# A change to a kernel

A Trainium2 kernel in raw Bass. Each change is traced through the code before it is run; then its result is given, and at the end why.

## The inputs

From the reference program:

~~~python
D_MODEL = 2048
BATCH = 1
SEQ = 256
DEPTH = 2
CTX_LEN = 256
GRID_W = 64
N_EVEN = (DEPTH + 1) // 2
N_ODD = DEPTH // 2
ADA_CHUNKS = 6
NORM_EPS = 1e-6
A_WIDTH = D_MODEL // 2
A_HEAD_DIM = 64
A_HEADS = A_WIDTH // (2 * A_HEAD_DIM)
ROPE_BASE = 10000.0
Q_BLOCK = 128
B_WIDTH = D_MODEL - A_WIDTH
B_HEAD_DIM = 64
B_HEADS = B_WIDTH // B_HEAD_DIM
DECAY_LORA = 64
ICLR_LORA = 64
GATE_LORA = 160
GN_EPS = 64e-5
B_COLS = 3 * B_WIDTH + 2 * DECAY_LORA + 2 * ICLR_LORA + GATE_LORA
IN_COLS = 3 * A_WIDTH + B_COLS
CONV_WIDTH = 31
CONV_CH = D_MODEL
D_FF = 4 * D_MODEL
kernel_name = 'hybrid_diffattn_rwkv7_conformer_dit'
~~~

The reference program's inputs, by name, type and shape:

~~~text
x: float32 [1, 256, 2048]
c: float32 [1, 2048]
ctx: float32 [1, 256, 2048]
c_ctx: float32 [2048]
ada_w: float32 [2, 2048, 12288]
ada_b: float32 [2, 12288]
norm1_g: float32 [2, 2048]
norm2_g: float32 [2, 2048]
mlp_w1: float32 [2, 2048, 8192]
mlp_w2: float32 [2, 8192, 2048]
mix_in_w: float32 [1, 2048, 6560]
mix_out_w: float32 [1, 2048, 2048]
q_norm_g: float32 [1, 64]
k_norm_g: float32 [1, 64]
lambda_q1: float32 [1, 64]
lambda_k1: float32 [1, 64]
lambda_q2: float32 [1, 64]
lambda_k2: float32 [1, 64]
subln_g: float32 [1, 128]
shift_mu: float32 [1, 3488]
decay_w0: float32 [1, 2, 1024]
decay_up: float32 [1, 2, 64, 1024]
iclr_a0: float32 [1, 2, 1024]
iclr_up: float32 [1, 2, 64, 1024]
gate_up: float32 [1, 160, 1024]
k_k: float32 [1, 1024]
k_a: float32 [1, 1024]
r_k: float32 [1, 16, 64]
gn_w: float32 [1, 1024]
gn_b: float32 [1, 1024]
conv_pw1_w: float32 [1, 2048, 4096]
conv_pw1_b: float32 [1, 4096]
conv_dw_w: float32 [1, 31, 2048]
conv_dw_b: float32 [1, 2048]
conv_ln_g: float32 [1, 2048]
conv_ln_b: float32 [1, 2048]
conv_pw2_w: float32 [1, 2048, 2048]
conv_pw2_b: float32 [1, 2048]
~~~

## The kernel

This version passes the check below. Parts that the changes do not touch are left out, as marked.

~~~python
from contextlib import ExitStack
import itertools
import numpy as np
import concourse.bass as bass
from concourse import mybir
ALU = mybir.AluOpType
ACT = mybir.ActivationFunctionType
F32 = mybir.dt.float32
F32R = mybir.dt.float32r
AX_X = mybir.AxisListType.X
P = 128
D = 2048
KT = D // P
SEQ = 256
# ... lines 15 to 20 left out
HEADS = 8
# ... lines 22 to 28 left out
TAPS = 31
PADW = TAPS // 2
# ... lines 31 to 34 left out
LEVELS = 6
HB = P // 2
def shape_constants():
# ... lines 38 to 52 left out
    lev = []
# ... lines 54 to 74 left out
class Steps:
# ... lines 76 to 85 left out
    def link(self, ins):
        self.inc(ins)
        self.wait()
# ... lines 89 to 101 left out
C_HR, C_OR, C_OKA = 10, 13, 16
C_N = 17
PE_F = 7
# ... lines 105 to 115 left out
class Pass:
    def __init__(self, reg, off):
        self.reg, self.off = reg, off
    def n(self, per, c=0):
        return self.reg * per + (self.off * per + c)
    def ds(self, n, first=0):
        return bass.ds(self.reg * n + (self.off * n + first), n)
    def next(self):
        return Pass(self.reg, self.off + 1)
    def last(self):
        return Pass(self.reg, self.off - 1)
# ... lines 127 to 138 left out
        sb("bv", P, SEQ)
# ... lines 140 to 144 left out
        sb("th", P, 2, TOK)
# ... lines 146 to 152 left out
        sb("kd", P, 2, TOK)
# ... lines 154 to 197 left out
def build_trunk(nc, a, out):
    with ExitStack() as top:
        def sb(stack, name, shape, dt=F32):
            return stack.enter_context(nc.sbuf_tensor(name, shape, dt))
        def sem(name):
            return top.enter_context(nc.semaphore(name))
# ... lines 204 to 206 left out
        ps = top.enter_context(nc.psum_tensor("ps", [P, 8, NB], F32))
# ... lines 208 to 214 left out
        part = line[:, 2:4, :]
# ... lines 216 to 218 left out
        ident = sb(top, "ident_t", [P, P])
# ... lines 220 to 271 left out
        rw, at = rwkv_memory(nc)
# ... lines 273 to 296 left out
        COLS = P0_ROWS + P1_ROWS + 2 * 96
# ... lines 298 to 304 left out
        norm_std, norm_xn, tr_ps, tr_ts, tr_hi, tr_lo = (sem(n) for n in ("norm_std", "norm_xn", "tr_ps", "tr_ts", "tr_hi", "tr_lo"))
# ... lines 306 to 319 left out
        def send(sp, src, n, before, between=None):
# ... lines 321 to 370 left out
        def pe_product(pe, m, groups, before_chunk=None, bank_free=None):
            for c in range(NCH):
# ... lines 373 to 376 left out
                for g, (stationary, wc, x_hi, x_lo, dst, opens) in enumerate(groups):
                    if c == 0 and bank_free:
                        bank_free(g)
                    for kk in range(CHUNK):
# ... lines 381 to 387 left out
                        for i, (l, r) in enumerate(seq):
                            mm = pe.matmul(dst, l, r, start=(first and i == 0 and opens), stop=(last and i == 2),
                                           skip_group_check=True)
# ... lines 391 to 409 left out
        def pe_joined(pe, m, base, before_chunk=None, bank_free=None):
            for c in range(NCH):
# ... lines 412 to 415 left out
                for j in range(4):
                    if c == 0 and j == 0:
                        bank_free()
                    for kk in range(CHUNK):
                        k = c * CHUNK + kk
                        both = xa[:, k, :, :].rearrange("p a t -> p (a t)")
                        pe.matmul(ps[:, base + j, :], split_hi[:, c, kk, j * P:(j + 1) * P], both, start=(k == 0), stop=False,
                                  skip_group_check=True)
# ... lines 424 to 426 left out
        def pe_transposes(pe, n0, src, tiles):
            per = NB // (tiles * P)
            for i in range(KT // per):
# ... lines 430 to 432 left out
                for j in range(per):
                    for t in range(tiles):
                        k = i * per + j
                        o = (j * tiles + t) * P
                        tr = pe.transpose(ps[:, n % 4, o:o + P], src[:, t, k * P:(k + 1) * P], ident[:, :])
                tr.then_inc(tr_ps, 1)
        def pe_first_turns(pe, k0, k1):
            for k in range(k0, k1):
                if k >= 4:
                    pe.wait_ge(xt_ok, k - 3)
                for t in range(4):
                    tr = pe.transpose(ps[:, k % 4, t * P:(t + 1) * P], xn4[:, t, k * P:(k + 1) * P], ident[:, :])
# ... lines 445 to 449 left out
        def dve_first_columns(dve, steps, p):
            dve.wait_ge(col_ps, 2 * p + 2)
            for st in range(2):
                for o in (4 * p, 16 + 4 * p):
                    ins = nc.vector.tensor_tensor(mcol[:, 32 * st + o:32 * st + o + 4], ps[:, 6, COLS + 32 * st + o:COLS + 32 * st + o + 4],
# ... lines 455 to 467 left out
        def dve_first_modulate(dve, k0, k1):
            for k in range(k0, k1):
# ... lines 470 to 472 left out
                for n, sh in ((0, 32), (1, 0)):
                    ins = nc.vector.tensor_scalar(tmpa[:, k % 2, n * SEQ:(n + 1) * SEQ], xT[:, k, n * SEQ:(n + 1) * SEQ],
# ... lines 475 to 507 left out
        def act_squares(act, steps, k, count, tiles=range(2)):
# ... lines 509 to 524 left out
        def dve_modulate(dve, n0, col, hi, lo, behind_first):
            g, sh = col
            for c in range(NCH):
                for n in (n0 + 2 * c, n0 + 2 * c + 1):
# ... lines 529 to 531 left out
                    for seg in range(2):
                        k = 2 * (n - n0) + seg
                        ins = nc.vector.tensor_scalar(tmpa[:, n % 2, seg * SEQ:(seg + 1) * SEQ], ps[:, n % 4, seg * SEQ:(seg + 1) * SEQ],
# ... lines 535 to 548 left out
        def act_stats(act, q, x, xn, tiles):
            for t in range(tiles):
                ins = nc.scalar.activation(xn[:, t, :], x[:, t, :], ACT.Square, accum_out=small[:, t:t + 1])
# ... lines 552 to 555 left out
        def dve_scale(dve, q, steps, x, xn, tiles):
            dve.wait_ge(norm_std, q + 1)
            steps.link(nc.vector.reciprocal(small[:, 8:8 + tiles], small[:, 4:4 + tiles]))
            for t in range(tiles):
                ins = nc.vector.tensor_scalar(xn[:, t, :], x[:, t, :], small[:, 8 + t:9 + t], None, ALU.mult)
# ... lines 561 to 737 left out
        def lambda_sums(dve, steps):
# ... lines 739 to 743 left out
            steps.link(nc.vector.tensor_scalar(sub, sub, 1.0 - LAM_INIT, None, ALU.mult))
            nc.vector.memset(lam[:, 6:7], 0.0).then_inc(at_rp, 1)
        def lambda_difference(dve, steps):
            dve.wait_ge(at_lam, 1)
            steps.link(nc.vector.tensor_tensor(lam[:, 4:5], lam[:, 3:4], lam[:, 2:3], ALU.subtract))
            steps.link(nc.vector.tensor_scalar(lam[:, 5:6], lam[:, 4:5], -LAM_INIT, None, ALU.add))
        def col_of(name, i=0, n=1):
            if name in P0:
                return pcol[:, 0, P0[name] + i:P0[name] + i + n]
# ... lines 753 to 767 stand in the diff
        FIRST_PREP = dict(norm=2, a=[2, 7], z=[2, 7], cum=[7, 2, 7, 2])
        def prep_bank(x, kind, n=0):
            banks = (FIRST_PREP if x.off == 0 else PREP)[kind]
            return banks if kind == "norm" else banks[n]
        KEYB, VALB, SOLB = [5, 3], [6, 4], [5, 6, 3, 4]
        GB, SB, QB, OB = [7, 2], [5, 6], [3, 4], [0, 1]
        NST = NSTEP - 1
        ST, EN = [0, P], [P, 0]
        def place(d, j):
            return SCAN[d][j // 2], own_half((j + d) % 2)
        def scores_at(j):
            return rw["scl"][:, :, j - 4, :, :] if j >= 4 else rw["scc"][:, :, j, :, :]
        def strict_scores(b):
            return rw["scl" if b else "scc"][:, :, :, 0, :]
        flat = lambda n: rw[n][:, :, :, :].rearrange("p d c s -> p (d c s)")
        lora_in = flat("ep").rearrange("p (j s t) -> p j s t", j=2, s=2)
        gate_rows = flat("en")[:, 0:2 * (SEQ + 2)].rearrange("p (s t) -> p s t", s=2)
# ... lines 785 to 791 stand in the diff
                for j, r0 in ((1, AW), (2, 2 * AW)):
                    pool.dma_start(R[:, j, :, 1:SEQ + 1], rwkv_d[x.ds(P, r0), :].rearrange("p (s t) -> p s t", s=2)).then_inc(rws["in"], 16)
                pool.dma_start(R[:, 0, 1, 1:SEQ + 1], rwkv_d[x.ds(P), SEQ:TOK]).then_inc(rws["in"], 16)
                pool.dma_start(rw["wup"][0:HD, :, :], a["decay_up"][0].rearrange("d r n -> r d n")[:, :, x.ds(P)]).then_inc(rws["in"], 16)
                pool.dma_start(rw["aup"][:, :], a["iclr_up"][0].rearrange("d r n -> (d r) n")[:, x.ds(P)]).then_inc(rws["in"], 16)
                pool.dma_start(rw["wup"][HD:HD + 1, :, :], a["decay_w0"][:, :, x.ds(P)]).then_inc(rws["in"], 16)
            def load_gate_up(x):
                pool.wait_ge(rws["g_ps"], x.n(1, 1))
                steps.inc_now()
                pool.dma_start(rw["gup"][:, 0, :], a["gate_up"][0, 0:P, x.ds(P)]).then_inc(rws["gin"], 16)
                pool.dma_start(rw["gup"][0:32, 1, :], a["gate_up"][0, P:GATE, x.ds(P)]).then_inc(rws["gin"], 16)
# ... lines 803 to 805 left out
            W, G, T = rws, nc.gpsimd, rw["table"]
            pool.wait_ge(W["cst"], 64)
            t12, kd, o = rw["t12"], rw["kd"], rw["o"]
            bonus = t12[:, 1, 0:SEQ]
            two = lambda x: x.rearrange("p (s t) -> p s t", s=2)
            column = lambda x, c: T[:, x.off, c:c + 1]
            def normalised(x):
# ... lines 813 to 815 left out
                pool.wait_ge(W["bv"], x.n(1, 1))
                steps.link(G.tensor_tensor(mixed, mixed, bonus_val[x.off % 2], ALU.add))
            def gated(x):
                pool.wait_ge(W["gc"], x.n(1, 1))
                G.tensor_tensor(yT[:, HEADS + x.off, :], mixed, gate_val, ALU.mult).then_inc(W["y"], 1)
                pool.wait_ge(W["y"], x.n(1, 2))
            def chunk_decays(x):
                pool.wait_ge(W["prod"], x.n(2, 2))
                for c in range(3):
                    for d in range(2):
                        steps.inc(G.tensor_tensor(rw["pm"][:, d, c, 0:1], rw["ep"][:, d, SCAN[d][c], EN[d]:EN[d] + 1],
                                                  rw["en"][:, d, SCAN[d][c + 1], ST[d]:ST[d] + 1], ALU.mult))
            def bonus_rows(x):
                steps.link(G.tensor_tensor(bonus, kd[:, 0, SEQ:TOK], kd[:, 1, SEQ:TOK], ALU.add))
                steps.link(G.tensor_scalar(bonus, bonus, column(x, C_RK), None, ALU.mult))
                G.tensor_tensor(bonus, bonus, rw["r"][:, :], ALU.mult).then_inc(W["pr"], 1)
                pool.wait_ge(W["pr"], x.n(1, 1))
            def shifted(x, n, src, tmp, dst):
                steps.link(G.tensor_tensor(tmp, src[..., 0:SEQ], src[..., 2:SEQ + 2], ALU.add))
                steps.link(G.tensor_scalar(tmp, tmp, column(x, C_HR + n), None, ALU.mult))
                steps.link(G.tensor_scalar(dst, src[..., 1:SEQ + 1], column(x, C_OR + n), None, ALU.mult))
                return G.tensor_tensor(dst, dst, tmp, ALU.add)
            def shifted_rows(x):
                pool.wait_ge(W["in"], x.n(96, 96))
# ... lines 840 to 845 stand in the diff
                x = Pass(0, i)
                chunk_decays(x)
# ... lines 848 to 856 stand in the diff
                if i == HEADS - 2:
                    gate_bias(pool, 0, 2)
                    for g in range(4):
                        gate_part(pool, 0, 0, 2, g)
        def act_lora_loads(act):
            for j, r0 in enumerate((WL0, AL0)):
                act.dma_start(lora_in[:, j, :, 1:SEQ + 1], rwkv_d[r0:r0 + P, :].rearrange("p (s t) -> p s t", s=2)).then_inc(rws["lora"], 16)
            act.dma_start(gate_rows[:, 0, 1:SEQ + 1], rwkv_d[GL0:GL0 + P, SEQ:TOK]).then_inc(rws["lora"], 16)
            act.dma_start(gate_rows[0:32, 1, 1:SEQ + 1], rwkv_d[GL0 + P:GL0 + GATE, SEQ:TOK]).then_inc(rws["lora"], 16)
        def act_lora_squash(act):
            W = rws
            act.wait_ge(W["init"], 1)
            nc.scalar.activation(rw["th"][:, 0, :], rw["t12"][:, 0, :], ACT.Tanh).then_inc(W["cst2"], 1)
            act.wait_ge(W["cst2"], 1)
            act.dma_start(rw["th"][0:HD, 1, :], rw["th"][HD:P, 0, :]).then_inc(W["th"], 16)
# ... lines 872 to 874 left out
        def act_constant_loads(act):
            for n in ("tri", "blk", "smask", "lmask"):
# ... lines 877 to 883 left out
                act.dma_start(dst, src).then_inc(rws["cst"], 16)
        def rwkv_act(act, steps, attention):
            W, T = rws, rw["table"]
            four = lambda b: ps[:, b, :].rearrange("p (t s) -> p t s", t=4)
            def key_squares(x):
                act.wait_ge(W["k"], x.n(1, 1))
                nc.scalar.activation(rw["t12"][:, 0, :], rw["k"][:, :], ACT.Square, scale=T[:, x.off, C_KK:C_KK + 1]).then_inc(W["sq"], 1)
            def rates(x):
                for d in range(2):
                    act.wait_ge(W["a_ps"], x.n(2, d + 3))
                    nc.scalar.activation(rw["a"][:, d, :], ps[:, prep_bank(x, "a", d), :], ACT.Sigmoid,
                                         bias=T[:, x.off, C_A0 + d:C_A0 + d + 1]).then_inc(W["a"], 1)
# ... lines 896 to 902 left out
            def exponentials(x, ns):
                for n in ns:
                    d, pr = n // 2, n % 2
                    act.wait_ge(W["cum_ps"], x.n(4, n + 1))
# ... lines 907 to 910 left out
                    nc.scalar.activation(rw["en"][:, d, 2 * pr:2 * pr + 2, :], src, ACT.Exp, scale=C_DECAY).then_inc(W["cum"], 1)
            def turned(x):
                for n, dst in enumerate([rw["vt"][:, :, :], rw["kht"][:, 0, :, :], rw["bht"][:, 0, :, :],
                                         rw["kht"][:, 1, :, :], rw["bht"][:, 1, :, :]]):
                    act.wait_ge(W["tr_ps"], x.n(5, n + 1))
                    nc.scalar.activation(dst, four(TRB[n]), ACT.Copy, scale=-1.0 if n in (2, 4) else 1.0).then_inc(W["tr"], 1)
# ... lines 917 to 919 left out
            def deviation(x):
                act.wait_ge(W["epi_ps"], x.n(3, 3))
                if x.off < HEADS - 1:
                    act.wait_ge(W["bv"], x.next().n(1, 1))
                nc.scalar.activation(gn_std, ps[:, EPI, SEQ:TOK], ACT.Sqrt, scale=1.0 / HD, bias=epsc[:, 1:2]).then_inc(W["sqo"], 1)
            def gate_values(x):
# ... lines 926 to 936 stand in the diff
                                     ACT.Copy).then_inc(W["so"], 1)
            def value_inputs(x, b):
                act.wait_ge(W["so_ps"], x.n(8, 3 + b))
                nc.scalar.activation(rw["rx"][:, 4 * b:4 * b + 4, :, 0, :], ps[:, VALB[b], :].rearrange("p (j h k) -> p j h k", h=2, k=HD),
                                     ACT.Copy).then_inc(W["so"], 1)
            def solutions(x, p):
                act.wait_ge(W["so_ps"], x.n(8, 5 + p))
                nc.scalar.activation(rw["uw"][:, 2 * p:2 * p + 2, :, :, :].rearrange("p j h q k -> p (j h q k)"), ps[:, SOLB[p], :],
                                     ACT.Copy).then_inc(W["so"], 1)
            def transitions(x):
                act.wait_ge(W["gg_ps"], x.n(4, 4))
                for d in range(2):
                    nc.scalar.activation(rw["gg"][:, d, :, :], ps[:, GB[d], 0:(NST - 1) * HD].rearrange("p (j k) -> p j k", k=HD),
                                         ACT.Copy).then_inc(W["gg"], 1)
            def state(x, j):
                act.wait_ge(W["st_ps"], x.n(NST, j + 1))
                o = slice(j * HD, (j + 1) * HD)
                if j % 2 == 0:
                    nc.scalar.activation(rw["sp"][:, j, :, :], ps[:, SB[0]:SB[1] + 1, o], ACT.Copy).then_inc(W["sp"], 1)
                else:
                    act.wait_ge(W["pr"], x.n(1, 1))
                    for d in range(2):
                        ins = nc.scalar.activation(rw["sp"][:, j, d, :], ps[:, SB[d], o], ACT.Copy, scale=rw["pm"][:, d, j // 2, 0:1])
                    ins.then_inc(W["sp"], 1)
            def inverse(x, first, last):
# ... lines 962 to 965 left out
                if not last:
                    decays(x.next())
                for k in range(NT_DVE):
# ... lines 969 to 975 left out
                    elif k == 2:
                        value_inputs(x, 0)
                    elif k == 3:
                        value_inputs(x, 1)
                    if 4 <= k < 8 and not last:
# ... lines 981 to 988 stand in the diff
                    key_norm(x.next())
            def scan(x, last):
                for p in range(4):
                    solutions(x, p)
                transitions(x)
                for j in range(NST):
                    state(x, j)
                if not last:
                    turned(x.next())
# ... lines 998 to 1040 left out
        def dve_lora(dve, steps, part):
            W, V = rws, nc.vector
            R, T, cur = rw["rkv"], rw["table"], rw["cur"]
            two = lambda x: x.rearrange("p (s t) -> p s t", s=2)
            kd0 = rw["kd"][:, 0, :]
# ... lines 1046 to 1066 left out
        def rwkv_dve(dve, steps, attention):
# ... lines 1068 to 1070 left out
            two = lambda x: x.rearrange("p (s t) -> p s t", s=2)
            kd0 = rw["kd"][:, 0, :]
            t12 = rw["t12"]
            four = lambda x: x.rearrange("p (t s) -> p t s", t=4)
            EX, IN = [0, 1], [1, 0]
            kd1 = rw["kd"][:, 1, :]
# ... lines 1077 to 1102 left out
            def shift_value(x, part):
                if part == 0:
                    steps.wait()
                    shift_sum(two(kd1), R[:, 2, :, :])
                elif part == 1:
                    shift_half(two(kd1), 2)
                else:
                    shift_mix(two(rw["v"][:, :]), R[:, 2, :, :], two(kd1), 2).then_inc(W["v"], 1)
# ... lines 1111 to 1115 left out
                    steps.inc(V.tensor_scalar(rw["kd"][:, :, :], rw["a"][:, :, :], cur[:, C_KA:C_KA + 1], cur[:, C_OKA:C_OKA + 1], ALU.mult, ALU.add))
# ... lines 1117 to 1119 left out
                    steps.inc(V.tensor_tensor(rw["kd"][:, :, :], rw["kd"][:, :, :], kb, ALU.mult))
# ... lines 1121 to 1134 left out
            def scaled_keys(x, d):
                dve.wait_ge(W["cum"], x.n(4, 2 * d + 2))
# ... lines 1137 to 1140 left out
            def scaled_queries(x):
                for d in range(2):
                    ins = V.tensor_tensor(rw["kx"][:, d, 0:2, 0, :], two(rw["kk"][:, 0:SEQ]), rw["ep"][:, d, 0:2, EX[d]:EX[d] + P], ALU.mult)
                    if d == 0:
                        steps.link(ins)
                ins.then_inc(W["prod"], 1)
            def late_queries(x):
                for d in range(2):
# ... lines 1149 to 1152 left out
                    ins = V.tensor_tensor(rw["kx"][:, d, 2:4, 1, :], two(rw["r"][:, :]), ep[:, 2:4, IN[d]:IN[d] + P], ALU.mult)
                    if d == 0:
                        steps.inc(ins)
                ins.then_inc(W["prod"], 1)
            def mask_early(x):
                m = rw["smask"][:, :, 0:2 * HB].rearrange("p (o s) n -> p o s n", o=1).to_broadcast([P, 2, 2, 2 * HB])
                for h in range(2):
                    dve.wait_ge(W["sc_ps"], x.n(NSC, h + 1))
                    V.tensor_tensor(rw["scc"][:, h, :, :, :].rearrange("p (c s) q t -> p c s (q t)", s=2),
                                    ps[:, EARLY_SC[h], :].rearrange("p (c s n) -> p c s n", c=2, s=2), m, ALU.mult).then_inc(W["sc"], 1)
            def mask_late(x, c, h):
                g = 2 * c + h
                dve.wait_ge(W["sc_ps"], x.n(NSC, 2 + g + 1))
                V.tensor_tensor(rw["scl"][:, h, 2 * c:2 * c + 2, :, :].rearrange("p s q t -> p s (q t)"),
                                ps[:, LATE_SC[c][h], :].rearrange("p (s n) -> p s n", s=2), rw["smask"][:, :, :], ALU.mult).then_inc(W["sc"], 1)
            def masked(x, k):
                lev, b = k // 2, k % 2
                m = rw["lmask"][:, lev, :, :].rearrange("p (o s) t -> p o s t", o=1).to_broadcast([P, 4, 2, HB])
                out = rw["mb"][:, b, :, :].rearrange("p (n s) t -> p n s t", s=2)
                if lev == 0:
                    dve.wait_ge(W["sc"], x.n(NSC, 6 if b else 2))
                    steps.link(V.tensor_tensor(out, strict_scores(b).rearrange("p h (c s) t -> p (h c) s t", s=2), m, ALU.mult))
# ... lines 1175 to 1183 stand in the diff
                V.tensor_tensor(rw["tt"][:, b, :, :], ps[:, ZB[b], :].rearrange("p (j s) -> p j s", s=HB), eye, ALU.add).then_inc(W["tt"], 1)
            def centred(x):
                dve.wait_ge(W["epi_ps"], x.n(3, 2))
                dve.wait_ge(W["o"], x.n(4, 4))
                V.scalar_tensor_tensor(out=rw["o"][:, :], in0=ps[:, EPI, 0:SEQ], scalar=-1.0 / HD, in1=rw["o"][:, :],
                                       op0=ALU.mult, op1=ALU.add).then_inc(W["om"], 1)
# ... lines 1190 to 1195 left out
            def affine(x):
                steps.wait()
                steps.inc(V.tensor_scalar(mixed, mixed, T[:, x.off, C_GW:C_GW + 1], T[:, x.off, C_GB:C_GB + 1], ALU.mult, ALU.add))
            def with_bonus(x):
                steps.wait()
                dve.wait_ge(W["bv"], x.n(1, 1))
                steps.inc(V.tensor_tensor(mixed, mixed, bonus_val[x.off % 2], ALU.add))
            def gated(x):
                dve.wait_ge(W["g_ps"], x.n(1, 2))
                V.tensor_tensor(yT[:, HEADS + x.off, :], mixed, ps[:, EPI, 0:SEQ], ALU.mult).then_inc(W["y"], 1)
            def bonus_values(x):
                dve.wait_ge(W["epi_ps"], x.n(3, 1))
                V.tensor_tensor(bonus_val[x.off % 2], ps[:, EPI, 0:SEQ], rw["v"][:, SEQ:TOK], ALU.mult).then_inc(W["bv"], 1)
            def inverse(x, first, last):
                mask_early(x)
                masked(x, 0)
                if not first:
                    centred(x.last())
# ... lines 1214 to 1230 stand in the diff
                for r in range(2):
                    q = rw["kx"][:, :, 2:4, 1, own_half(r)]
                    V.tensor_tensor(q, ps[:, QB[r], 0:4 * HB].rearrange("p (d t s) -> p d t s", d=2, t=2), q, ALU.add).then_inc(W["o"], 1)
            def scan(x, first, last):
                if last:
                    group_scales(x, first)
                    late_corrections(x)
                    return
                n = x.next()
# ... lines 1240 to 1252 left out
            def outputs(x):
# ... lines 1254 to 1259 left out
                for h in range(2):
                    cross = lambda b: b.rearrange("p (t q s) -> p t q s", t=2, q=2)[:, :, 1 - h, :]
                    o = cross(rw["o"][own_half(h), :])
                    V.tensor_tensor(o, o, cross(ps[own_half(h), OB[1 - h], 0:SEQ]), ALU.add).then_inc(W["o"], 1)
# ... lines 1264 to 1308 left out
        def rwkv_pe(pe, attention):
# ... lines 1310 to 1335 left out
            def decay_sums(x, n):
# ... lines 1337 to 1351 left out
                mm.then_inc(W["cum_ps"], 1)
            def turn(x, n):
# ... lines 1354 to 1358 left out
                for t in range(4):
                    tile = R["v"][:, t * P:(t + 1) * P] if n == 0 else src[:, d, t, :]
                    tr = pe.transpose(ps[:, TRB[n], t * P:(t + 1) * P], tile, ident[:, :])
                tr.then_inc(W["tr_ps"], 1)
            def early_scores(x):
                pe.wait_ge(W["prod"], x.n(2, 1))
                pe.wait_ge(W["tr"], x.n(5, 2))
                for j in range(4):
                    for d in range(2):
                        t, q = place(d, j)
                        for h in range(2):
# ... lines 1370 to 1372 left out
                            if (j, d) == (3, 1):
                                mm.then_inc(W["sc_ps"], 1)
            def late_scores(x, c):
                if c == 0:
                    pe.wait_ge(W["prod"], x.n(2, 2))
                    pe.wait_ge(W["tr"], x.n(5, 5))
                else:
                    pe.wait_ge(W["sc"], x.n(NSC, 1))
                for s in range(2):
                    for d in range(2):
                        t, q = place(d, 4 + 2 * c + s)
                        for h in range(2):
# ... lines 1385 to 1388 left out
                            if (s, d) == (1, 1):
                                mm.then_inc(W["sc_ps"], 1)
            def opened(x, b, first, last):
                pe.wait_ge(W["sc"], x.n(NSC, 6 if b else 2))
                if not first:
                    pe.wait_ge(W["o"], x.last().n(4, 4))
                if b and not last:
                    pe.wait_ge(W["a"], x.next().n(2, 2))
# ... lines 1397 to 1423 stand in the diff
            def variance(x):
                pe.wait_ge(W["sqo"], x.n(2, 1))
                pe.matmul(ps[:, EPI, SEQ:TOK], R["blk"][:, :], R["t12"][:, 0, 0:SEQ], start=True, stop=True).then_inc(W["epi_ps"], 1)
            def gates(x):
                pe.wait_ge(W["gin"], x.n(32, 32))
                pe.wait_ge(W["sqo"], x.n(2, 1 if x.off < HEADS - 1 else 2))
# ... lines 1430 to 1436 left out
            def inverse(x, first, last):
                early_scores(x)
                if not last:
                    rates(x.next(), 0)
# ... lines 1441 to 1444 left out
                if not last:
                    rates(x.next(), 1)
                opened(x, 0, first, last)
                update(x, 0)
                if not first:
                    variance(x.last())
                if not last:
                    decays(x.next(), 0)
                opened(x, 1, first, last)
# ... lines 1454 to 1464 stand in the diff
                            gates(x.last())
                    elif k in (2, 3):
                        value_inputs(x, k - 2, last)
                    elif 4 <= k < 8 and not last:
                        decay_sums(x.next(), k - 4)
# ... lines 1470 to 1472 left out
                    elif k == 9 and not last:
                        key_norm(x.next())
                update(x, NS - 2)
                update(x, NS - 1)
            def turned_keys(x, s):
                for c in range(4):
                    for r in range(2):
                        d = (s + r) % 2
                        t, q = place(d, 2 * c + s)
                        mm = pe.matmul(ps[q, KEYB[s], c * P:(c + 1) * P], R["kx"][:, d, t, 0, q], ident[:, :], start=True, stop=True)
                mm.then_inc(W["so_ps"], 1)
            def value_inputs(x, b, last):
                if b and not last:
                    pe.wait_ge(W["lw"], x.next().n(2, 1))
                for j in range(4 * b, 4 * b + 4):
                    for h in range(2):
                        for d in range(2):
                            t, q = place(d, j)
# ... lines 1491 to 1499 stand in the diff
                    for h in range(2):
                        for d in range(2):
                            q = place(d, j)[1]
                            o = (2 * (j % 2) + h) * P
                            mm = pe.matmul(ps[q, SOLB[p], o:o + P], R["tt"][q, j // 4, 4 * h + j % 4, :],
                                           R["rx"][q, j, h, :, :].rearrange("p q k -> p (q k)"), start=True, stop=True)
                mm.then_inc(W["so_ps"], 1)
            def kept_states(x, d, last):
                if d == 0 and not last:
                    pe.wait_ge(W["lw"], x.next().n(2, 2))
                if d == 1:
                    pe.wait_ge(W["bv"], x.n(1, 1))
                    pe.wait_ge(W["sqo"], x.n(2))
                for h in range(2):
                    eyes = R["eye"][half(h), :].rearrange("p (o s) -> p o s", o=1).to_broadcast([HD, NST - 1, HD])
                    mm = pe.matmul(ps[half(h), GB[d], 0:(NST - 1) * HD].rearrange("p (j k) -> p j k", k=HD), ident[half(h), half(h)], eyes,
# ... lines 1516 to 1525 left out
            def additions(x, js):
                for j in js:
                    for part in range(2):
                        for h in range(2):
                            for d in range(2):
                                t, q = place(d, j)
                                l, r = ((R["kht"][q, d, t, half(h)], R["vt"][q, t, half(h)]), (R["bht"][q, d, t, half(h)], R["uw"][q, j, h, 0, :]))[part]
                                mm = pe.matmul(ps[half(h), SB[d], j * HD:(j + 1) * HD], l, r, start=(j == 0 and part == 0), stop=(part == 1),
                                               skip_group_check=True)
# ... lines 1535 to 1551 left out
            def output_columns(d, j, h, rows):
                t, q = place(d, j)
                o = (t - 2) * P + q.start
                return ps[half(h), OB[rows], o:o + HB]
            def state_outputs(x, j):
                for d in range(2):
                    t, q = place(d, j)
                    for h in range(2):
                        mm = pe.matmul(output_columns(d, j, h, h), R["sp"][half(h), j - 1, d, :], R["kx"][half(h), d, t, 1, q],
                                  start=False, stop=(j >= 6), skip_group_check=True)
                return mm
            def inner_outputs(x, j):
                for part in range(2):
                    for h in range(2):
                        for d in range(2):
                            t, q = place(d, j)
                            l, r = ((R["vt"][q, t, half(h)], 3), (R["uw"][q, j, h, 0, :], 2))[part]
                            rows = q.start // HB
# ... lines 1570 to 1576 stand in the diff
                    pe.wait_ge(W["nrm"], x.next().n(1, 1))
                solutions(x, 2)
                solutions(x, 3)
                pe.wait_ge(W["so"], x.n(8, 6))
                pe.wait_ge(W["gg_ps"], x.n(4, 2))
                additions(x, (0, 2))
                transitions(x, (1, 3))
                pe.wait_ge(W["so"], x.n(8, 8))
# ... lines 1585 to 1760 left out
        def act_rest(act, steps):
# ... lines 1762 to 1808 left out
            def tap_weights(f, taps):
                for t in taps:
                    ins = nc.scalar.activation(tap_weight(f, t), sel[:, :], ACT.Copy, scale=dwc[:, KT - PE_F + f, t:t + 1])
                    if t == TAPS - 1:
                        ins.then_inc(tap_w, 1)
            for n in range(8):
# ... lines 1815 to 1820 left out
                for j in range(4):
                    src = ps[:, 4 + 2 * (n % 2) + j // 2, (j % 2) * SEQ:(j % 2 + 1) * SEQ]
                    bias = col_of("pw1b", (n % 2) * KT + 4 * b + j)
                    if n % 2 == 0:
                        ins = nc.scalar.activation(quad(tmpa[:, :, :])[:, j, :], src, ACT.Identity, bias=bias)
                    else:
                        ins = nc.scalar.activation(gpad[:, 4 * b + j, PADW:PADW + SEQ], src, ACT.Sigmoid, bias=bias)
# ... lines 1828 to 1869 left out
        def dve_rest(dve, steps):
# ... lines 1871 to 1982 left out
            def tap(f, t):
                x, wt = gpad[:, f, t:t + SEQ], dwc[:, f, t:t + 1]
                if t == 0:
                    ins = V.tensor_scalar(cu[:, f, :], x, wt, col_of("dwb", f), ALU.mult, ALU.add)
                else:
                    dve.wait_ge(steps.sem, done[f])
                    ins = V.scalar_tensor_tensor(out=cu[:, f, :], in0=x, scalar=wt, in1=cu[:, f, :], op0=ALU.mult, op1=ALU.add)
# ... lines 1990 to 2055 left out
        def pe_rest(pe):
            stage_end(pe, 3)
            pe.wait_ge(rws["y"], HEADS + 1)
            def two(f):
                return lambda g: f() if g == 0 else None
# ... lines 2061 to 2142 left out
            def quarters_summed(f):
# ... lines 2144 to 2146 left out
                for r in range(4):
                    mm = pe.matmul(ps[32 * r:32 * r + 32, sum_bank(f), SEQ:2 * SEQ], sel[:, :], quarters[:, f % 2, r, :], start=True, stop=True,
                                   skip_group_check=True)
# ... lines 2150 to 2276 left out
        def _(act):
# ... lines 2278 to 2332 left out
            A = at
# ... lines 2334 to 2396 left out
        def _(dve):
# ... lines 2398 to 2457 left out
            A = at
# ... lines 2459 to 2489 left out
            def outputs(i):
# ... lines 2491 to 2494 left out
                for t in range(2):
                    ins = nc.vector.tensor_scalar(A["on"][:, t, :], ps[:, 5, t * P:(t + 1) * P], st[:, 48 + t:49 + t], None, ALU.mult)
# ... lines 2497 to 2530 left out
        def _(pe):
# ... lines 2532 to 2534 left out
            for q in range(ADA_A):
                for c in range(NCH):
                    pe_ada_chunk(pe, q, q, c, q % 2, q - 1 if q >= 2 else None)
                if q == 1:
# ... lines 2539 to 2544 left out
                    for k in range(KT):
                        tr = pe.transpose(ps[:, 7, k * TAPS:(k + 1) * TAPS], dwr[:, k * P:(k + 1) * P], ident[0:TAPS, 0:TAPS])
# ... lines 2547 to 2577 left out
            A = at
            def turned(i):
# ... lines 2580 to 2589 left out
                for t in range(4):
                    tr = pe.transpose(ps[:, 0, t * P:(t + 1) * P], k[:, t, :], ident[:, :])
                tr.then_inc(at_tp, 1)
                for t in range(2):
                    tr = pe.transpose(ps[:, 1, t * P:(t + 1) * P], q[:, t, :], ident[:, :])
# ... lines 2595 to 2605 left out
            def maps_turned(i):
                for t in range(2):
                    pe.wait_ge(at_p, i * 2 + (t + 1))
                    for k in range(4):
                        tr = pe.transpose(ps[:, k // 2, (k % 2) * SEQ + t * P:(k % 2) * SEQ + (t + 1) * P],
# ... lines 2611 to 2623 left out
            def outputs_turned(i):
                pe.wait_ge(at_on, i + 1)
                for t in range(2):
                    tr = pe.transpose(ps[:, 5, SEQ + t * P:SEQ + (t + 1) * P], A["on"][:, t, :], ident[:, :])
# ... lines 2628 to 2678 left out
~~~

## The check

Each version is built for the chip and then run in the instruction-level simulator with its race detector on. The run must end, and the outputs must be finite and agree with the reference within bounds. A version can fail by a data race, a semaphore race, a deadlock, NaN or inf, wrong values, a read of memory that it has not written, or a refusal by the build. The simulator fills memory that was never written with NaN and refuses most reads of bytes that still belong to an earlier tile.

## Change 1, to the kernel above

~~~diff
--- before.py
+++ after.py
@@ -753,15 +753,17 @@
             return pcol[:, 1, P1[name] + i:P1[name] + i + n]
         rws = {n: sem("rw_" + n) for n in (
             "cst", "cst2", "lora", "init", "in", "gin", "k", "sq", "nrm_ps", "nrm", "a_ps", "a", "z_ps", "lw",
-            "cum_ps", "cum", "v", "prod", "tr_ps", "tr", "sc_ps", "sc", "mb", "mt_d", "mbt_ps", "mt_a", "z_lev", "zz", "tt", "th",
+            "cum_ps", "cum", "v", "prod", "tr_ps", "tr", "sc_ps", "sc", "mb", "mt_d", "z_lev", "zz", "tt", "th",
             "so_ps", "so", "gg_ps", "gg", "qx_ps", "o_ps", "o", "st_ps", "sp", "epi_ps", "om", "sqo", "pr",
             "g_ps", "y", "bv", "khd", "rs", "gc")}
-        ZB, MB = [0, 1], [4, 7]
+        ZB = [0, 1]
         NT_DVE = 2 * (LEVELS - 1)
         NS = 2 * LEVELS
         NSC = 6
         EARLY_SC, LATE_SC = [3, 4], [[7, 5], [6, 3]]
         own_half = lambda d: slice(d * HB, (d + 1) * HB)
+        rows32 = lambda e, c: slice(e * HB + c * HB // 2, e * HB + (c + 1) * HB // 2)
+        corner = lambda e, i: ((e + i) % 2, (e + i + 1) % 2)
         TRB = [3, 4, 5, 6, 7]
         EPI = 2
         PREP = dict(norm=3, a=[1, 1], z=[4, 7], cum=[5, 3, 6, 5])
@@ -785,7 +787,7 @@
         def rwkv_pool(pool, steps, first):
             R = rw["rkv"]
             def load_inputs(x):
-                pool.wait_ge(rws["v"], x.n(1, 1))
+                pool.wait_ge(rws["v"], min(x.off, 1))
                 pool.wait_ge(rws["z_ps"], x.n(2, 2))
                 pool.wait_ge(rws["a_ps"], x.n(2, 2))
                 steps.inc_now()
@@ -840,6 +842,14 @@
                 steps.link(shifted(x, 0, R[:, 0, 1, :], kd[:, 1, 0:SEQ], rw["r"][:, :]))
                 shifted(x, 1, R[:, 1, :, :], two(kd[:, 0, :]), two(rw["k"][:, :])).then_inc(W["k"], 1)
                 pool.wait_ge(W["k"], x.n(1, 1))
+            def value_parts(x):
+                kd0, kd1 = two(kd[:, 0, :]), two(kd[:, 1, :])
+                steps.link(G.tensor_tensor(kd1, R[:, 2, :, 0:SEQ], R[:, 2, :, 2:SEQ + 2], ALU.add))
+                steps.link(G.tensor_scalar(kd1, kd1, column(x, C_HR + 2), None, ALU.mult))
+                steps.link(G.tensor_scalar(kd0, R[:, 2, :, 1:SEQ + 1], column(x, C_OR + 2), None, ALU.mult))
+            def value_rows(x):
+                pool.wait_ge(W["bv"], x.last().n(1, 1))
+                G.tensor_tensor(rw["v"][:, :], kd[:, 0, :], kd[:, 1, :], ALU.add).then_inc(W["v"], 1)
             stage_end(pool, 2)
             load_inputs(Pass(0, 1))
             for i in range(HEADS):
@@ -848,9 +858,12 @@
                 bonus_rows(x)
                 if i + 1 < HEADS:
                     shifted_rows(x.next())
+                    value_parts(x.next())
                 load_gate_up(x)
                 if i + 2 < HEADS:
                     load_inputs(Pass(0, i + 2))
+                if i + 1 < HEADS:
+                    value_rows(x.next())
                 if i:
                     normalised(x.last())
                     gated(x.last())
@@ -926,11 +939,11 @@
                 act.wait_ge(W["g_ps"], x.n(1, 2))
                 nc.scalar.activation(gate_val, ps[:, EPI, 0:SEQ], ACT.Copy).then_inc(W["gc"], 1)
             def level_values(x, k):
-                act.wait_ge(W["mb"], x.n(NT_DVE, k + 1))
+                if k < NT_DVE - 2:
+                    act.wait_ge(W["mb"], x.n(NT_DVE - 2, k + 1))
+                else:
+                    act.wait_ge(W["z_lev"], x.n(NS, k + 1))
                 nc.scalar.activation(rw["zz"][:, k % 2, :, :], ps[:, ZB[k % 2], :].rearrange("p (j s) -> p j s", s=HB), ACT.Copy).then_inc(W["zz"], 1)
-            def last_turned(x, b):
-                act.wait_ge(W["mbt_ps"], x.n(2, b + 1))
-                nc.scalar.activation(rw["mt"][:, b, :, :], ps[:, MB[b], :].rearrange("p (j s) -> p j s", s=HB), ACT.Copy).then_inc(W["mt_a"], 1)
             def turned_keys(x, s):
                 act.wait_ge(W["so_ps"], x.n(8, s + 1))
                 nc.scalar.activation(rw["rx"][:, s:NSTEP:2, :, 1, :], ps[:, KEYB[s], :].rearrange("p (c h k) -> p c h k", h=2, k=HD),
@@ -981,8 +994,6 @@
                         exponentials(x.next(), (k - 4,))
                     if k == 7 and not last:
                         key_squares(x.next())
-                    if k >= NT_DVE - 2:
-                        last_turned(x, k - (NT_DVE - 2))
                 if not first:
                     deviation(x.last())
                 if not last:
@@ -1175,9 +1186,17 @@
                 else:
                     dve.wait_ge(W["z_lev"], x.n(NS, k - 1))
                     V.tensor_tensor(out, ps[:, ZB[b], :].rearrange("p (n s t) -> p n s t", s=2, t=HB), m, ALU.mult).then_inc(W["mb"], 1)
-                    dve.wait_ge(W["mb"], x.n(NT_DVE, k - 1))
-                if lev < LEVELS - 1:
-                    V.transpose(rw["mt"][:, b, :, :].rearrange("p j s -> p (j s)"), rw["mb"][:, b, :, :].rearrange("p j s -> p (j s)")).then_inc(W["mt_d"], 1)
+                    dve.wait_ge(W["mb"], x.n(NT_DVE - 2, k - 1))
+                V.transpose(rw["mt"][:, b, :, :].rearrange("p j s -> p (j s)"), rw["mb"][:, b, :, :].rearrange("p j s -> p (j s)")).then_inc(W["mt_d"], 1)
+            def crossed(x, b):
+                dve.wait_ge(W["z_lev"], x.n(NS, NT_DVE - 1 + b))
+                z = ps[:, ZB[b], :].rearrange("p (i s t) -> p i s t", s=2, t=HB)
+                m = rw["mt"][:, b, :, :].rearrange("p (i s) t -> p i s t", s=2)
+                for e in range(2):
+                    for o in range(2):
+                        r, c = corner(e, o)
+                        ins = V.transpose(m[rows32(e, c), :, o, rows32(0, r)], z[rows32(e, r), :, o, rows32(0, c)])
+                ins.then_inc(W["mt_d"], 1)
             def solved(x, b):
                 dve.wait_ge(W["z_lev"], x.n(NS, NS - 1 + b))
                 eye = rw["eye"][:, :].rearrange("p (o s) -> p o s", o=1).to_broadcast([P, 8, HB])
@@ -1214,17 +1233,15 @@
                 for c in range(2):
                     for h in range(2):
                         mask_late(x, c, h)
-                for k in range(1, NS):
+                for k in range(1, NT_DVE):
                     masked(x, k)
+                crossed(x, 0)
+                crossed(x, 1)
                 bonus_values(x)
+                solved(x, 0)
                 if not last:
                     n = x.next()
                     current(n)
-                    dve.wait_ge(W["bv"], x.n(1, 1))
-                    dve.wait_ge(W["k"], n.n(1, 1))
-                    for part in range(3):
-                        shift_value(n, part)
-                solved(x, 0)
                 solved(x, 1)
             def late_corrections(x):
                 dve.wait_ge(W["qx_ps"], x.n(1, 1))
@@ -1397,27 +1414,24 @@
                 pe.matmul(ps[:, ZB[b], :], ident[:, :], strict_scores(b), start=True, stop=False, skip_group_check=True)
             def update(x, k):
                 b = k % 2
-                if k < NT_DVE:
-                    pe.wait_ge(W["mt_d"], x.n(NT_DVE, k + 1))
-                else:
-                    pe.wait_ge(W["mt_a"], x.n(2, b + 1))
+                pe.wait_ge(W["mt_d"], x.n(NS, k + 1))
                 if k >= 2:
                     pe.wait_ge(W["zz"], x.n(NT_DVE, k - 1))
+                if k >= NT_DVE:
+                    for i in range(8):
+                        for e in range(2):
+                            r, c = corner(e, i)
+                            q, t = rows32(e, c), rows32(0, c)
+                            mm = pe.matmul(ps[rows32(e, r), ZB[b], i * HB + t.start:i * HB + t.stop], R["mt"][q, b, i, rows32(0, r)],
+                                           R["zz"][q, b, i, t], start=False, stop=True, skip_group_check=True)
+                    mm.then_inc(W["z_lev"], 1)
+                    return
                 for i in range(8):
                     for e in range(2):
                         z = strict_scores(b)[own_half(e), i // 4, i % 4, :] if k < 2 else R["zz"][own_half(e), b, i, :]
                         mm = pe.matmul(ps[own_half(e), ZB[b], i * HB:(i + 1) * HB], R["mt"][own_half(e), b, i, :], z,
                                        start=False, stop=True, skip_group_check=True)
                 mm.then_inc(W["z_lev"], 1)
-            def turn_last(x, b):
-                pe.wait_ge(W["mb"], x.n(NT_DVE, NT_DVE - 1 + b))
-                pe.wait_ge(W["so"], x.n(8, 4))
-                for j in range(8):
-                    for e in range(2):
-                        h = own_half(e)
-                        mm = pe.matmul(ps[h, MB[b], j * HB:(j + 1) * HB], R["mb"][h, b, j, :], ident[h, h], start=(j == 0), stop=True,
-                                       skip_group_check=True)
-                mm.then_inc(W["mbt_ps"], 1)
             def mean(x):
                 pe.wait_ge(W["o"], x.n(4, 4))
                 pe.matmul(ps[:, EPI, 0:SEQ], R["blk"][:, :], R["o"][:, :], start=True, stop=True).then_inc(W["epi_ps"], 1)
@@ -1454,11 +1468,8 @@
                 if not last:
                     decays(x.next(), 1)
                 turned_keys(x, 0)
-                for k in range(1, NS):
-                    if k >= NT_DVE:
-                        turn_last(x, k - NT_DVE)
-                    if k < NT_DVE:
-                        update(x, k)
+                for k in range(1, NT_DVE):
+                    update(x, k)
                     if k == 1:
                         turned_keys(x, 1)
                         if not first:
@@ -1491,9 +1502,11 @@
                             o = (2 * (j % 4) + h) * HD
                             mm = pe.matmul(ps[q, VALB[b], o:o + HD], scores_at(j)[q, h, 1, :], R["vt"][q, t, half(h)], start=True, stop=True)
                 mm.then_inc(W["so_ps"], 1)
-            def solutions(x, p):
+            def solutions(x, p, last=False):
                 if p == 0:
                     pe.wait_ge(W["so"], x.n(8, 4))
+                    if not last:
+                        pe.wait_ge(W["cum"], x.next().n(4, 4))
                 if p % 2 == 0:
                     pe.wait_ge(W["tt"], x.n(2, p // 2 + 1))
                 for j in (2 * p, 2 * p + 1):
@@ -1570,7 +1583,7 @@
                             mm = pe.matmul(output_columns(d, j, h, rows), l, scores_at(j)[q, h, r, :],
                                            start=(part == 0 and j == 4), stop=(part == 1), skip_group_check=True)
             def scan(x, last):
-                solutions(x, 0)
+                solutions(x, 0, last)
                 solutions(x, 1)
                 kept_states(x, 1, last)
                 if not last:
~~~

### Trace

1. The hunks in order.
- H1: semaphores `mbt_ps` and `mt_a` and banks `MB = [4, 7]` go; `rows32` and `corner` are added.
- H2: Pool `load_inputs` waits `v >= min(x.off, 1)` in place of `x.n(1, 1)`.
- H3, H4: Pool gains `value_parts` (writes `kd`, reads `R[:, 2]`) and `value_rows` (waits `bv`, writes `rw["v"]`, increments `v`).
- H5, H6: ACT `level_values` waits `mb` with stride `NT_DVE - 2`, or `z_lev` for k >= 8; `last_turned` goes.
- H7, H8: DVE `masked` runs k = 1..9; new `crossed` transposes from `ps[ZB[b]]` into `mt`; `shift_value(n, ...)` and its `bv`, `k` waits go.
- H9, H10: PE `update` waits `mt_d` with stride `NS`; k >= 10 uses 32-row matmuls; `turn_last` goes.
- H11, H12: `solutions(x, 0, last)` waits for `cum` of the next pass.

2. Constants: `LEVELS = 6`, so `NT_DVE = 10`, `NS = 12`, `HB = 64`, `HEADS = 8`, `ZB = [0, 1]`.

3. Count of `mt_d`. `masked` k = 0..9 gives 10 and `crossed` gives 2, 12 per pass. `update(x, k)` waits `x.n(12, k + 1)`: pass 0 waits 1..12, pass 7 waits 85..96. The counts agree. `z_lev` keeps 12 per pass, since both branches of `update` end in `mm.then_inc(W["z_lev"], 1)`.

4. Count of `mb`. It is incremented only for lev >= 1, k = 2..9, 8 per pass (formerly k = 2..11, 10, matching the old stride `NT_DVE`). `masked` waits `x.n(8, k - 1)`, 1..8, its own increment. ACT waits `x.n(8, k + 1)` for k = 0..7, 1..8. Stride 8 fits both.

5. Do ACT and DVE now meet on one bank? For k = 8, `level_values` waits `z_lev >= x.n(12, 9)` and reads `ps[:, 0, :]` whole. `crossed(x, 0)` waits `x.n(NS, NT_DVE - 1 + 0)` = `x.n(12, 9)` and reads `ps[:, ZB[0], :]` = bank 0. For k = 9 and b = 1 both wait for 10 and read bank 1. The old wait `mb >= x.n(10, k + 1)` put the ACT read after the DVE read of the same bank (`masked(x, k + 2)`). The new branch holds no wait on `mt_d`, and `crossed` holds no wait on `zz`. In pass 0, ACT at k = 8 comes after k = 7 (`mb >= 8`, DVE `masked` 9), and DVE's next PSUM read is `crossed(x, 0)`, so both are released by the same increment from `update(x, 8)`. `crossed` reads `rows32(e, r)` for (e, o) = (0,0): r = 0, rows 0–31; (0,1): r = 1, rows 32–63; (1,0): r = 1, rows 96–127; (1,1): r = 0, rows 64–95, all four quadrants. The Trainium skill, "PSUM — Partial Sum Buffer", states that any two different engines on one bank and quadrant raise a collision, a ScalarE read with a VectorE read included. This pair is unordered on every pass. Lines 969–975 of ACT `inverse` are left out; the printed waits give no order.

6. Writes after those reads. `update(x, 10)` writes bank 0 after `mt_d >= 11` (the last transpose of `crossed(x, 0)` carries the increment) and `zz >= x.n(10, 9)` (ACT k = 8). Both readers are done before the PE writes. `crossed(x, 0)` overwrites `mt[:, 0]`, last read by `update(x, 8)`, whose increment is the 9 it waits for.

7. Blocks read by `update` at k >= 10. It reads `mt[rows32(e, c), b, i, rows32(0, r)]` with `corner(e, i)`; `crossed` writes `m[rows32(e, c), :, o, rows32(0, r)]` with o = i % 2, and `corner` depends on i only through parity. Every block read is written. `zz[q, b, i, t]` lies inside the full copy by ACT.

8. Row tiles in one bank. For i = 0: e = 0 has q = rows 0–31, output rows 0–31? `corner(0, 0)` = (0, 1), so r = 0, c = 1: q = rows 32–63, output rows 0–31. e = 1: (1, 0): q = rows 64–95, output rows 96–127. i = 1, e = 0: (1, 0): q = rows 0–31, output 32–63; e = 1: (0, 1): q = 96–127, output 64–95. Each output quadrant is always written from one row tile among these matmuls, so they do not pair two row tiles in one bank and quadrant. They follow waits on `mt_d` that lie behind the completed `update(x, 8)` and `(x, 9)`. `start=False` adds onto columns that `opened` wrote with `start=True`.

9. Legality of `crossed`. One PSUM input, fp32 blocks of 32 partitions by 32 columns, output starting in another quadrant. Whether the builder accepts a DVE transpose from PSUM with shifted partitions the Trainium skill does not say; a refusal is possible but not shown.

10. Count of `v`. Pass 0 is shifted on DVE in left-out lines; Pool `value_rows` adds passes 1..7, one each. `load_inputs(Pass(0, 1))` waits 1; later loads wait 1, and rely on the three `steps.link` calls of `value_parts`, which finish the reads of `R[:, 2]` before the DMAs are issued. That closes the overwrite of `R` by those later loads.

11. `value_rows(x.next())` waits `bv >= x.next().last().n(1, 1)` = i + 1, DVE `bonus_values(x)`, a reader of `rw["v"]`. It has no link after it, and reads `kd`. Next pass's DVE write of `kd` (lines 1111–1119) has its waits left out; PE `turn` likewise (1354–1358). Next on Pool come `normalised` and `chunk_decays(x.next())`, which waits `prod`. Whether DVE's `kd` write for pass n waits for `v` or only `k` is not printed. If it waits only for `k`, `value_parts` and `value_rows` would race with it on `kd`: a second possible data race.

12. Waits lost with `turn_last`: `mb` and `so >= x.n(8, 4)`. `solutions(x, 0)` still waits `so >= x.n(8, 4)`, and now `cum >= x.next().n(4, 4)`, which covers ACT's reads of banks 5, 3, 6, 5 before `SOLB` is written. ACT raises `cum` at k = 4..7, before anything that waits on `solutions`, so no cycle forms.

13. Deadlock check on `bv`: `bonus_values(x)` waits `epi_ps`, from the PE in `inverse`; Pool `gated(x.last())` now follows `value_rows`, which waits `bv` of pass i. DVE `bonus_values(x)` prints no wait on `y`. No cycle in the printed lines.

14. Weighing. The counts agree and no cycle is shown. The unordered ACT and DVE reads of banks 0 and 1 (step 5) occur in pass 0 on every schedule, at k = 8 and 9; the `kd` hazard (step 11) is only possible, and a refusal (step 9) is unproven. The expected first failure is a PSUM bank conflict, reported as a data race.

Verdict before the run: it fails with a data race (chance of passing: 30 in 100).

### Result

The version failed with a data race.

~~~text
PsumBankConflict: PSUM bank conflict (core 0): Activation READ(ps) and the earlier DVE READ(ps) both use PSUM bank 0, partitions 0-31, and nothing orders them: the earlier instruction is DVE instruction #748 and engine Activation is only synchronized with DVE instructions through #746.
Prior Instruction I-7916 : DVE StreamTranspose wait:S[rw_z_lev]>=9 out=[dt.float32@rw_mt_set+32768:[[1024, 32], [128, 4], [1, 32]]] in=[dt.float32@ps_set+32:[[4096, 32], [128, 4], [1, 32]]] 
Current Instruction I-3710 : ACT Activation wait:S[rw_z_lev]>=9 out=[dt.float32@rw_zz_set:[[1024, 128], [1, 512]]] in=[dt.float32@ps_set:[[4096, 128], [1, 512]], 0, 1, 0] func=ActivationFunctionType.Copy  update:S[rw_zz]++1
~~~

## Trying a fix

Step 5 found this: the Activation with `rw_z_lev` >= 9 is `level_values` at k = 8, the earlier StreamTranspose is in `crossed(x, 0)`, both on bank 0. ACT must wait for `crossed(x, b)`, at `mt_d` k + 3, restoring the DVE-first order. k = 9 on bank 1 needs it too.

~~~diff
--- before.py
+++ after.py
@@ -943,5 +943,5 @@
                     act.wait_ge(W["mb"], x.n(NT_DVE - 2, k + 1))
                 else:
-                    act.wait_ge(W["z_lev"], x.n(NS, k + 1))
+                    act.wait_ge(W["mt_d"], x.n(NS, k + 3))
                 nc.scalar.activation(rw["zz"][:, k % 2, :, :], ps[:, ZB[k % 2], :].rearrange("p (j s) -> p j s", s=HB), ACT.Copy).then_inc(W["zz"], 1)
             def turned_keys(x, s):
~~~

At k = 8 and 9 the wait is for 11 and 12 of the 12 `mt_d` increments per pass, so each ACT copy follows all four transposes of its bank. `crossed` waits only for `z_lev`, which `update(x, 8)` and `(x, 9)` raise before needing these copies, so no cycle appears. The `z_lev` order is kept through DVE. The remaining risk is the `kd` handoff of step 11, or a left-out use of `v`, which the first message may have hidden. Chance of passing: 66 in 100.

The patched version passed the check.

The run confirms that ordering ACT's copies at k = 8 and 9 behind `crossed` closes the conflict, with every count reachable; the patched version was not run on a chip. It is a cure: the two bank reads can no longer overlap, and the rule asks for no more than that. The reverse order, a `zz` wait in `crossed`, would be another place. The forecast's worry about `kd` and `v` rested on left-out lines and did not show.

## Why change 1 failed

The rule, from the Trainium skill, "PSUM — Partial Sum Buffer": two engines that access one bank and quadrant at the same time collide, reads against reads included.

Before the change the same ACT copies waited on `mb` >= `x.n(NT_DVE, k + 1)`, raised by the DVE read of that bank in `masked(x, k + 2)`.

A chip could be harmed: where the reads overlap, that page reports `PSUM_COLLISION` and wrong data read.

The trace in hindsight. The verdict before the run was right, and step 5 decided it.

Settled doubts: step 9's possible refusal did not occur, since the build accepted the DVE transpose from PSUM, and the patched version passed with it; this says nothing of the chip. Step 11's possible second fault, the `kd` hazard of `value_parts` and `value_rows`, lies in lines the patched version keeps, and the race detector reported nothing there; the waits that order it are not printed.

Resting on left-out lines: step 5 (part of ACT `inverse`), step 10 (the pass 0 increment of `v`), step 11, and step 13 (the PE source of `epi_ps`).

To carry over. When a change replaces a wait on one engine's PSUM read by a wait on the matmul's semaphore, list every engine that reads or writes that bank and quadrant after the same increment: a ScalarE read and a VectorE read need an order between them too.
